# A change to a kernel

A Trainium2 kernel in raw Bass. Each change is traced through the code before it is run; then its result is given, and at the end why.

## The inputs

From the reference program:

~~~python
D_MODEL = 1024
BATCH = 1
SEQ = 256
DEPTH = 1
DEC_BATCH = 1
DEC_SEQ = 2048
PAST_LEN = 128
MIX_POOL = D_MODEL // 4
MIX_LRU = D_MODEL // 2
MIX_CONV = D_MODEL // 4
MIX_WIDTH = MIX_POOL + MIX_LRU + MIX_CONV
IN_COLS = MIX_POOL + 2 * MIX_LRU + 2 * MIX_CONV
POOL_WINDOWS = (2, 4, 8, 16)
POOL_GROUPS = len(POOL_WINDOWS)
POOL_GROUP_WIDTH = MIX_POOL // POOL_GROUPS
LRU_HEADS = 8
LRU_HEAD_DIM = MIX_LRU // LRU_HEADS
LRU_CONV_WIDTH = 4
RG_C = 8.0
CONV_WIDTH = 31
CONV_GROUPS = 4
N_EXPERTS = 16
CAPACITY_FACTOR = 2
D_FF_EXPERT = 11 * D_MODEL // 8
RMS_EPS = 1e-6
GN_EPS = 1e-5
kernel_name = 'hybrid_pool_rglru_conformer_ec_encoder'
~~~

The reference program's inputs, by name, type and shape:

~~~text
x_prompt: float32 [1, 256, 1024]
x_sample: float32 [1, 2048, 1024]
norm1_g: float32 [1, 1024]
w_in: float32 [1, 1024, 1792]
pool_w: float32 [1, 4, 64, 64]
pool_scale: float32 [1, 256]
lru_conv_w: float32 [1, 4, 512]
lru_conv_b: float32 [1, 512]
lru_wa: float32 [1, 2, 8, 64, 64]
lru_ba: float32 [1, 2, 512]
lru_wx: float32 [1, 2, 8, 64, 64]
lru_bx: float32 [1, 2, 512]
lru_lambda: float32 [1, 2, 512]
conv_dw_w: float32 [1, 31, 256]
conv_dw_b: float32 [1, 256]
conv_gn_g: float32 [1, 256]
conv_gn_b: float32 [1, 256]
conv_pw_w: float32 [1, 256, 256]
conv_pw_b: float32 [1, 256]
w_out: float32 [1, 1024, 1024]
norm2_g: float32 [1, 1024]
router_w: float32 [1, 1024, 16]
exp_w_gate: float32 [1, 16, 1024, 1408]
exp_w_up: float32 [1, 16, 1024, 1408]
exp_w_down: float32 [1, 16, 1408, 1024]
final_g: float32 [1024]
~~~

## The kernel

This version passes the check below. Parts that the changes do not touch are left out, as marked.

~~~python
from contextlib import ExitStack
import concourse.bass as bass
from concourse import mybir
F32 = mybir.dt.float32
F32R = mybir.dt.float32r
BF16 = mybir.dt.bfloat16
I32 = mybir.dt.int32
ALU = mybir.AluOpType
ACT = mybir.ActivationFunctionType
AX = mybir.AxisListType
P = 128
D = 1024
KD = D // P
SAMPLE, PROMPT = 2048, 256
T = SAMPLE + PROMPT
NT = T // P
ST = SAMPLE // P
PTL = PROMPT // P
E = 16
# ... lines 20 to 22 left out
CAP_P = 2 * PROMPT // E
SLOTS = CAP_S + CAP_P
PITCH = 320
BLK = 32
NB = SLOTS // BLK
NLRU = 4
RMS_EPS = 1e-6
GN_EPS = 1e-5
PAD = 16
ROW = PAD + SAMPLE + PAD + PROMPT + PAD
LO, HI = PAD, ROW - PAD
SEQ = [(PAD, SAMPLE), (PAD + SAMPLE + PAD, PROMPT)]
SEG = [(512 * s, PAD + 512 * s, 512) for s in range(SAMPLE // 512)] + [(SAMPLE, SEQ[1][0], PROMPT)]
NS = len(SEG)
C_IDENT, C_MEAN, C_TRI, C_ONES, C_SAME, C_IOTA = 0, 128, 256, 384, 512, 640
# ... lines 38 to 41 left out
C_PART = C_CAP + 2 * E
C_N = C_PART + 2
# ... lines 44 to 49 left out
V_LRU = V_PSC + 2
L_CW, L_CB, L_BA, L_BX, L_LAM, L_N = 0, 4, 5, 7, 9, 11
V_N = V_LRU + NLRU * L_N
LK = NLRU
# ... lines 54 to 59 stand in the diff
PER_SLOT = CHUNKS // RAW
PARTS = P // CAP_P
QD = D // PARTS
LATE = 4 * (4 * NT * E + 2 * 2 * E + 4 * NT + 6 * P) + 2 * (6 * NT * E + 3 * P) + 768
DIGITS = 10
GELU_K = 1.5957691216057308
def wait(eng, sem, value):
    if isinstance(value, int) and value <= 0:
        return
    eng.wait_ge(sem, value)
def apart(eng, passed):
    eng.sem_inc(passed, 1)
class Steps:
    def __init__(self, eng, sem):
        self.eng, self.sem, self.base, self.n = eng, sem, 0, 0
    def done(self, ins):
        ins.then_inc(self.sem, 1)
        self.n += 1
    def wait(self):
        self.eng.wait_ge(self.sem, self.base + self.n)
    def link(self, ins):
        self.done(ins)
        self.wait()
# ... lines 83 to 88 left out
def encoder_layer(nc, x, consts, vecs, norm1_g, w_in, pool_w, lru_wa, lru_wx, conv_pw_w, w_out,
                  norm2_g, router_w, w_gate, w_up, w_down, final_g, y):
    ctx = ExitStack()
    with ctx:
        sem_of = lambda name: ctx.enter_context(nc.semaphore(name))
        base = -(-nc.sbuf_base // 64) * 64
        limit = nc.sbuf_usable_end
        class Region:
            def __init__(self, at):
                self.at = at
            def take(self, name, shape, dt):
                size = 2 if dt == BF16 else 4
                for n in shape[1:]:
                    size *= n
                t = nc.alloc_sbuf_tensor_at(name, shape, dt, offset=self.at)
                self.at = -(-(self.at + size) // 32) * 32
                assert self.at <= limit, (name, self.at, limit)
                return t
        keep = Region(base)
        cst = keep.take("cst", [P, C_N], F32)
# ... lines 109 to 113 left out
        gain_a = keep.take("gain_a", [P, D], F32)
# ... lines 115 to 130 left out
        normT = lower.take("normT", [P, KD, T], F32)
        w_ring_at = lower.at
        w_ring = lower.take("w_ring", [P, 2, KD, P], F32)
        bd_w = lower.take("bd_w", [P, 4, P], F32)
        bd_pool = lower.take("bd_pool", [P, 2, P], F32)
        pw_sb = lower.take("pw_sb", [P, 2, 256], F32)
        rows_at = lower.at
# ... lines 138 to 147 stand in the diff
        slot_hi = late.take("slot_hi", [P, NT, E], I32)
        slot_lo = late.take("slot_lo", [P, NT, E], I32)
        gate_parts = late.take("gate_parts", [P, NT, E, 3], BF16)
# ... lines 151 to 198 left out
        x_h = s5.take("x_h", [P, KD, PITCH], F32R)
        x_l = s5.take("x_l", [P, KD, PITCH], F32R)
# ... lines 201 to 203 left out
        xT = s5.take("xT", [P, KD, SLOTS], F32)
# ... lines 205 to 212 left out
        search = Region(search_at)
        aff_t = search.take("aff_t", [P, T], F32)
        aff_rep = Region(search.at).take("aff_rep", [P, NT, P // E, E], F32)
        over_t = search.take("over_t", [P, T], BF16)
# ... lines 217 to 223 stand in the diff
        resid = nc.dram_tensor("resid", [T, D], F32, kind="Internal").ap()
        resid_parts = resid.rearrange("t (q n) -> (t q) n", n=QD)
        tokens = nc.dram_tensor("tokens", [T, D], F32, kind="Internal").ap()
        token_parts = tokens.rearrange("t (q n) -> (t q) n", n=QD)
        def turned(ap, first=0, count=KD):
            ap = ap.rearrange("p (q k i) -> p q k i", q=PARTS, k=KD)
# ... lines 230 to 232 left out
        def gain_of(v):
            return v.rearrange("(k q i) -> q k i", q=PARTS, k=KD)
        ident = cst[:, C_IDENT:C_IDENT + P]
        mean_w = cst[:, C_MEAN:C_MEAN + P]
        cst_ld, vec_ld = sem_of("cst_ld"), sem_of("vec_ld")
        passed = sem_of("passed")
        gain_a_ld, gain_b_ld = sem_of("gain_a_ld"), sem_of("gain_b_ld")
        bd_zeroed = sem_of("bd_zeroed")
# ... lines 241 to 249 stand in the diff
        seg_full, seg_out = sem_of("seg_full"), sem_of("seg_out")
        glu = sem_of("glu")
        conv_done = sem_of("conv_done")
# ... lines 253 to 283 left out
            ("oh_ready", "list_mm", "list_ready", "list_moved"))
        x_got = [sem_of(f"x_got{g}") for g in range(3)]
        x_turned, xh_done, xl_done = (sem_of(n) for n in ("x_turned", "xh_done", "xl_done"))
# ... lines 287 to 299 stand in the diff
            return rows[:, 7, (k % 4 - 2) * D:(k % 4 - 1) * D]
        W_USED0 = SPLIT
        REL0 = PER_REL = KF + KD
        HH0 = 2
        early_bank = lambda t, h: (NS + 2 * (t % E_PS) + h) % 8
        S3_TURN, S3_LOGIT = 5, 7
        def over_tiles(e, body, step=None, per=0):
# ... lines 307 to 317 left out
        def ring_tiles(e, body, step=None, per=0):
            for t in range(2):
                body(t, t, 0)
            with e.Fori(0, (NT - 2) // 4) as i:
                if step:
                    step.enter(i, per)
                for q in range(4):
                    body(4 * i + q + 2, (q + 2) % 4, i + (q + 2) // 4)
                if step:
                    step.leave((NT - 2) // 4)
        block = ctx.enter_context(nc.Block())
# ... lines 329 to 356 stand in the diff
                        for g, src in ((0, lru_wa), (1, lru_wx)):
                            e.dma_start(bd_w[64 * h:64 * h + 64, 2 * d + g, 64 * h:64 * h + 64],
                                        src[d, bass.ds(2 * l + h, 1), :, :].rearrange("a i j -> i (a j)")
# ... lines 360 to 379 left out
            e.wait_ge(seg_out, NS * (G_PM0 + 1))
            store_row(10, 0, 0)
            e.wait_ge(seg_out, NS * (G_PM1 + 1))
            store_row(11, 1, 1)
            e.wait_ge(seg_out, NS * (G_PW0 + 1))
            store_row(2, 6, 2)
            e.wait_ge(seg_out, NS * (G_PW1 + 1))
            store_row(4, 7, 3)
            with e.Fori(0, NLRU - 1) as l:
# ... lines 389 to 395 stand in the diff
                e.wait_ge(lru_out, l + 1)
                apart(e, passed)
                store_row(6, 2 + l, 4)
            def wo_load(*places):
                for n in places:
                    k = WO_ORDER[n]
                    if n < 2:
                        e.wait_ge(seg_full, NS * (G_LOOP + PER_L * (NLRU - 2) + 5 + n))
# ... lines 404 to 409 left out
            def early_mix(t):
                if t < 2:
                    e.wait_ge(seg_full, NS * (G_LOOP + PER_L * (NLRU - 2) + 6))
                elif t < E_IN:
                    e.wait_ge(seg_full, NS * (G_LOOP + PER_L * (NLRU - 1) + 4))
                else:
                    e.wait_ge(ei_lo, t - E_IN + 1)
                for half in range(2):
                    e.dma_start(e_in[t % E_IN][:, 2 * half:2 * half + 2, :],
                                mix_v[:, 6 * half:6 * half + 2, t * P:(t + 1) * P]).then_inc(ei_ld[t % E_IN], 16)
            def early_x(t):
                if t == 0:
                    e.wait_ge(bd_lo, NLRU)
                    e.wait_ge(seg_full, NS * (G_PW1 + 1))
                elif t < E_X:
                    e.wait_ge(seg_full, NS * (G_LOOP + PER_L * (NLRU - 1) + 4))
                else:
                    e.wait_ge(e_st[t % E_X], 16 * (t // E_X))
                e.dma_start(e_x[t % E_X][:], x_rows(t)).then_inc(ex_ld[t % E_X], 16)
# ... lines 429 to 431 left out
            def s3_load(t, p):
                wait(e, mi_lo, t - 1)
# ... lines 434 to 494 left out
            e.wait_ge(wo_lo, KD)
            for n in range(RAW):
                chunk_load(0, n)
            for q in range(PARTS):
                e.dma_start(gain_a[:, q * QD:(q + 1) * QD].rearrange("p (k i) -> p k i", k=KD),
                            gain_of(final_g)[q, :, :].partition_broadcast(P)).then_inc(gain_a_ld, 16)
# ... lines 501 to 510 left out
            def f_load(t, q):
                wait(e, f_y, t - 3)
                apart(e, passed)
                e.dma_start(fin_x[:, q, :], resid[bass.ds(t * P, P), :]).then_inc(fx_ld[q], 16)
            def f_store(t, p):
                e.wait_ge(f_y, t + 1)
                apart(e, passed)
                e.dma_start(y[bass.ds(t * P, P), :], fin_y[:, p, :]).then_inc(f_st[p], 16)
            for t in range(2):
                f_load(t, t)
            f_load(2, 2)
# ... lines 522 to 536 stand in the diff
        def _(pool):
            e = pool
            step = Steps(e, pool_step)
# ... lines 540 to 549 stand in the diff
            mid = slice(LO, HI)
            def gelu_cube(l):
                e.wait_ge(ge_arg, l + 1)
                e.tensor_tensor(rows[:, 6, mid], rows[:, 6, mid], rows[:, 8, mid], ALU.mult).then_inc(ge_out, 1)
            def gated(l, d):
                e.wait_ge(seg_out, NS * (G_LOOP + PER_L * l + 2 * d + 2))
# ... lines 556 to 565 left out
            def gather(nx):
                e.wait_ge(list_ready, nx + 1)
                if not (isinstance(nx, int) and nx == 0):
                    e.wait_ge(x_turned, 3 * nx)
# ... lines 570 to 574 left out
                for g in range(3):
                    e.wait_ge(x_got[g], 48 * nx + 48)
            def pool_expert(ex, last):
# ... lines 578 to 582 left out
                for c in range(NB):
                    e.wait_ge(y_out, NB * ex + c + 1)
                    apart(e, passed)
                    e.indirect_dma_start(resid_parts, bass.IndirectOffsetOnAxis(ap=idx_cur[:, c:c + 1], axis=0),
                                         y_rows[:, c, :], None, compute_op=ALU.add).then_inc(added, 16)
# ... lines 588 to 598 left out
        def _(act):
            e = act
            step = Steps(e, act_step)
            def rms(x_ap, junk, which, q, ready):
                one = slice(q, q + 1)
# ... lines 604 to 623 stand in the diff
            step.link(e.activation(sp[:, 0, :, :], lam, ACT.Abs))
            e.activation(sp[:, 1, :, :], sp[:, 0, :, :], ACT.Exp, scale=-1.0).then_inc(sp_ready, 1)
            def evac(g, row, func, between=(), **kw):
                for s, (t0, c0, n) in enumerate(SEG):
                    e.wait_ge(seg_full, NS * g + s + 1)
                    e.activation(rows[:, row, c0:c0 + n], ps[:, s, 0:n], func, **kw).then_inc(seg_out, 1)
                    for at, work in between:
                        if at == s:
                            work()
            V, C, S = (0, 3), (2, 4), (1, 5)
            def gn_square(i):
                for s, (t0, c0, n) in enumerate(SEG):
                    e.wait_ge(centred, NS * i + s + 1)
                    e.activation(rows[:, V[i], c0:c0 + n], rows[:, C[i], c0:c0 + n],
                                 ACT.Square).then_inc(squared, 1)
            def gn_scale(i):
                evac((G_VAR0, G_VAR1)[i], V[i], ACT.Ln, bias=GN_EPS)
                e.wait_ge(seg_out, NS * ((G_VAR0, G_VAR1)[i] + 1))
                e.activation(rows[:, V[i], LO:HI], rows[:, V[i], LO:HI], ACT.Exp, scale=-0.5
                             ).then_inc(gn_norm, 1)
            def gn_affine(i):
                g, b = vec[:, V_GNG + i:V_GNG + i + 1], vec[:, V_GNB + i:V_GNB + i + 1]
                e.wait_ge(gn_sil, i + 1)
                step.link(e.activation(rows[:, S[i], LO:HI], rows[:, C[i], LO:HI], ACT.Sigmoid,
                                       scale=g, bias=b))
                e.activation(rows[:, C[i], LO:HI], rows[:, C[i], LO:HI], ACT.Identity, scale=g, bias=b
                             ).then_inc(gn_aff, 1)
            def bd_high(l):
                e.wait_ge(bdw_ld, 16 * 8 * (l + 1))
                if not (isinstance(l, int) and l == 0):
                    e.wait_ge(seg_full, NS * (G_LOOP + PER_L * (l - 1) + 4))
                e.activation(bd_parts[:, 0, :, :], bd_w[:], ACT.Copy).then_inc(bd_hi, 1)
# ... lines 656 to 664 stand in the diff
            evac(G_P0, 10, ACT.Identity)
            evac(G_P1, 11, ACT.Identity)
            e.wait_ge(glu, 2)
            gn_square(0)
            evac(G_U, 7, ACT.Identity)
            gn_scale(0)
            evac(G_GT, 8, ACT.Identity, between=((0, lambda: gn_affine(0)), (3, lambda: gn_square(1))))
# ... lines 672 to 678 left out
            for i in range(2):
                e.wait_ge(gn_out, i + 1)
                evac(G_PW0 + i, C[i], ACT.Identity, bias=vec[:, V_PWB + i:V_PWB + i + 1],
                     between=((1, lambda: u_high(0)),) if i == 1 else ())
            for s in (2, 3):
                e.wait_ge(mix_st[s], 32)
            e.wait_ge(rows_zeroed, 7)
            e.wait_ge(sp_set, 2)
            def wo_high(*places):
                for n in places:
                    e.wait_ge(wo_ld[n % 4], 16 * (n // 4 + 1))
                    e.activation(wo_h[:, WO_ORDER[n], :], wo_in(n), ACT.Copy).then_inc(wo_hi, 1)
            def early_high(*tiles):
                for t in tiles:
# ... lines 693 to 695 left out
                    e.activation(e_h[t % E_MIX][:], e_in[t % E_IN][:], ACT.Copy).then_inc(ei_hi, 1)
            def lru_tile(l, last):
# ... lines 698 to 702 left out
                def gate(d, k):
                    off = (L_BA, L_BX)[k]
                    for s, (t0, c0, n) in enumerate(SEG):
                        e.wait_ge(seg_full, NS * (g0 + 2 * d + k) + s + 1)
                        e.activation(rows[:, 3 * d + k, c0:c0 + n], ps[:, s, 0:n], ACT.Sigmoid,
                                     bias=at(off + d)).then_inc(seg_out, 1)
# ... lines 709 to 773 left out
            for b in (1, 3):
                e.wait_ge(aff_turned, b + 1)
                e.activation(aff_t[:, 512 * b:512 * b + 512], ps[:, b, :], ACT.Copy).then_inc(aff_moved, 1)
# ... lines 777 to 782 left out
            def x_high(nx, g):
                e.wait_ge(x_turned, 3 * nx + 3)
                if not (isinstance(nx, int) and nx == 0):
                    e.wait_ge(w_used, W_USED0 + CHUNKS * (nx - 1) + 2 * KF)
                e.activation(x_h[:, 4 * g:4 * g + 4, 0:SLOTS], xT[:, 4 * g:4 * g + 4, :], ACT.Copy
                             ).then_inc(xh_done, 1)
# ... lines 789 to 794 left out
            def act_expert(ex, last):
                for n in range(CHUNKS):
# ... lines 797 to 805 left out
                    if 2 <= n <= 2 * KF and n % 2 == 0:
                        j = n // 2 - 1
                        e.wait_ge(rel, REL0 + PER_REL * ex + j + 1)
                        e.activation(h_h[:, j, 0:SLOTS], hid[:, j % 2, :], ACT.Copy).then_inc(hh_done, 1)
                    if ahead and n == 2 * KF:
                        high(ex, n + AHEAD)
                    if n in (2 * KF + 1, 2 * KF + 2) and not last:
                        x_high(ex + 1, n - 2 * KF - 1)
                scaled_rows(ex)
# ... lines 815 to 822 stand in the diff
            def f_tile(t, q, k):
                e.wait_ge(fx_ld[q], 16 * k + 16)
                rms(fin_x[:, q, :], fin_sq[:], 2, q, f_sd)
            ring_tiles(e, f_tile, step, 4)
        @block.tensor
# ... lines 828 to 862 stand in the diff
                    pairs = mats(s, t0, c0, n)
                    for m, (lhs, rhs) in enumerate(pairs):
# ... lines 865 to 875 stand in the diff
                                       start=k == 0, stop=k == KD - 1)
                    ins.then_inc(seg_full, 1)
                    for at, work in between:
# ... lines 879 to 885 stand in the diff
                for s in segs:
                    t0, c0, n = SEG[s]
                    q = NS * i + s
                    wait(e, centred, q - 2)
                    e.matmul(ps[:, 5 + q % 3, 0:n], mean_w, rows[:, (2, 4)[i], c0:c0 + n],
                             start=True, stop=True).then_inc(mean_full, 1)
            def var_of(i):
                for s, (t0, c0, n) in enumerate(SEG):
                    wait(e, seg_out, NS * ((G_VAR0, G_VAR1)[i] - 1) + s + 1)
# ... lines 895 to 902 stand in the diff
            z_first(G_U, 6)
            var_of(0)
            z_first(G_GT, 7, between=((0, lambda: mean_of(1, 0, 1, 2)), (1, lambda: mean_of(1, 3, 4))))
# ... lines 906 to 914 left out
            def lru_tile(l, last):
                e.wait_ge(bd_lo, l + 1)
                e.wait_ge(u_lo, l + 1)
                for d in range(2):
                    for k in range(2):
                        g = G_LOOP + PER_L * l + 2 * d + k
                        segments(g, lambda s, t0, c0, n: [
                            (bd_parts[:, a, 2 * d + k, :], u_parts[:, b, c0:c0 + n])
# ... lines 923 to 929 stand in the diff
            lru_tile(NLRU - 1, True)
            def early_half(t, h):
                cols = slice(512 * h, 512 * h + 512)
                if h == 0:
                    e.wait_ge(ei_lo, t + 1)
                    if t == 1:
                        e.wait_ge(seg_out, NS * (G_LOOP + PER_L * (NLRU - 1) + 4))
# ... lines 937 to 939 left out
                for m, k in enumerate(EARLY_K):
                    for lhs, rhs in ((e_l, wo_h), (e_h, wo_l), (e_h, wo_h)):
                        n += 1
                        ins = e.matmul(ps[:, early_bank(t, h), :], lhs[t % E_MIX][:, m, :], rhs[:, k, cols],
                                       start=n == 1, stop=n == 12)
                ins.then_inc(e_full, 1)
# ... lines 946 to 949 left out
            def out_half(t, p, h):
                cols = slice(512 * h, 512 * h + 512)
                n = 0
                for k in range(LK):
                    for lhs, rhs in ((mix_l, wo_h), (mix_h, wo_l), (mix_h, wo_h)):
                        n += 1
                        ins = e.matmul(ps[:, 1 + 2 * p + h, :], lhs[:, p, k, :], rhs[:, 2 + k, cols],
                                       start=n == 1, stop=n == 3 * LK)
                ins.then_inc(out_full, 1)
            def s3_turn(t, p):
                e.wait_ge(s3_hr, t + 1)
                wait(e, s3_eva, t)
                wait(e, s3_evd, t)
                src = lambda k: s3_h[:, p, k * P:(k + 1) * P]
                turn(S3_TURN, src, (0, 4))
                turn(S3_TURN + 1, src, (4, 8)).then_inc(s3_tr, 1)
            def s3_logits(t, p):
# ... lines 967 to 969 left out
                for k in range(KD):
                    ins = e.matmul(ps[:, S3_LOGIT, 0:E], s3_hT[:, p, k, :], router[:, k, :],
# ... lines 972 to 993 left out
            def count(mask):
                for c, tiles in ((0, range(ST)), (E, range(ST, NT))):
                    for t in tiles:
                        ins = e.matmul(ps[:, 7, c:c + E], ones_bf[:], mask[:, t, :],
                                       start=t == tiles[0], stop=t == tiles[-1])
                return ins
            for t in range(NT):
                if t in (0, 8):
                    e.wait_ge(aff_ready, 2 + t // 8)
                ins = e.transpose(ps[:, t // 4, t % 4 * P:t % 4 * P + P],
# ... lines 1004 to 1006 left out
            for n in range(DIGITS):
                e.wait_ge(th_ge, n + 1)
                e.matmul(ps[:, 6, 0:2], same_e[:], hit[:], start=True, stop=True).then_inc(th_cnt, 1)
            e.wait_ge(thr_ready, 2)
            for g in range(2):
                ins = e.transpose(ps[:, 6, g * E:(g + 1) * E], thr_row[:, g, :], cst[0:E, C_IDENT:C_IDENT + E])
            ins.then_inc(thr_wide, 1)
            def ranks(mask):
                e.matmul(ps[:, 6, 0:NT * E], tri_bf[:], mask[:].rearrange("p t e -> p (t e)"),
                         start=True, stop=False, skip_group_check=True)
                for first, end in ((0, ST), (ST, NT)):
                    for t in range(first, end - 1):
                        n = end - 1 - t
                        ins = e.matmul(ps[:, 6, (t + 1) * E:end * E].rearrange("p (t e) -> p t e", e=E),
# ... lines 1021 to 1028 left out
            def slot_list(nx):
                e.wait_ge(oh_ready, 2 * nx + 2)
                wait(e, list_ready, nx)
                for c, tiles, n in ((0, range(ST), NB - 1), (NB - 1, range(ST, NT), 1)):
                    for t in tiles:
                        ins = e.matmul(ps[:, 4, 5 * c:5 * c + 5 * n], onehot[:, t, :],
                                       placed[:, t, 0:n, :].rearrange("p c n -> p (c n)"),
                                       start=t == tiles[0], stop=t == tiles[-1])
                ins.then_inc(list_mm, 1)
            def pe_expert(ex, last):
                for n in range(CHUNKS):
                    e.wait_ge(lo_done, CHUNKS * ex + n + 1)
                    slot = n % SPLIT
                    wh = lambda k: w_h[:, slot, k * P:(k + 1) * P]
                    wl = lambda k: w_l[:, slot, k * P:(k + 1) * P]
                    if n < 2 * KF:
# ... lines 1045 to 1051 stand in the diff
                        for k in range(KD):
                            for lhs, rhs in ((wl, x_h), (wh, x_l), (wh, x_h)):
                                m += 1
                                ins = e.matmul(ps[:, bank, 0:SLOTS], lhs(k), rhs[:, k, 0:SLOTS],
                                               start=m == 1, stop=m == 3 * KD)
                    else:
                        dd = n - 2 * KF
                        bank = 2 + dd % 2
# ... lines 1060 to 1066 left out
                        for k in range(KF):
                            if dd == 0 and k == KF - 1:
                                e.wait_ge(hl_done, KF * ex + KF)
                            for lhs, rhs in ((wl, h_h), (wh, h_l), (wh, h_h)):
                                m += 1
                                ins = e.matmul(ps[:, bank, 0:SLOTS], lhs(k), rhs[:, k, 0:SLOTS],
                                               start=m == 1, stop=m == 3 * KF)
                    ins.then_inc(w_used, 1)
# ... lines 1075 to 1078 left out
                pe_expert(ex, ex == E - 1)
        @block.vector
        def _(dve):
            e = dve
# ... lines 1083 to 1108 stand in the diff
            e.tensor_copy(ones_bf[:], cst[:, C_ONES:C_ONES + P]).then_inc(bf_set, 1)
            e.tensor_copy(iota_bf[:], cst[:, C_IOTA:C_IOTA + BLK]).then_inc(bf_set, 1)
            e.tensor_copy(moving[:, :, 0:2], cst[:, C_ID:C_ID + 2 * NT].rearrange("p (t c) -> p t c", c=2)
                          ).then_inc(bf_set, 1)
# ... lines 1113 to 1133 left out
            def centre(i, *segs):
                for s in segs:
                    t0, c0, n = SEG[s]
                    q = NS * i + s
                    e.wait_ge(mean_full, q + 1)
                    seg = rows[:, C[i], c0:c0 + n]
# ... lines 1140 to 1145 stand in the diff
                tap = lambda k: vec[:, V_DW + 31 * i + k:V_DW + 31 * i + k + 1]
                step.link(e.tensor_scalar(rows[:, c, mid], rows[:, v, LO - 15:HI - 15], tap(0),
                                          vec[:, V_DWB + i:V_DWB + i + 1], ALU.mult, ALU.add))
                for k in range(1, 31):
                    ins = e.scalar_tensor_tensor(out=rows[:, c, mid], in0=rows[:, v, LO - 15 + k:HI - 15 + k],
                                                 scalar=tap(k), in1=rows[:, c, mid],
                                                 op0=ALU.mult, op1=ALU.add)
                    if k < 30:
                        step.link(ins)
                    else:
                        ins.then_inc(conv_done, 1)
# ... lines 1157 to 1161 left out
            def lru_conv(l):
# ... lines 1163 to 1165 left out
                for k in range(1, 4):
                    ins = e.scalar_tensor_tensor(out=c, in0=u[:, LO - 2 + k:HI - 2 + k], scalar=at(L_CW + k),
# ... lines 1168 to 1170 left out
                    else:
                        ins.then_inc(u_conv, 1)
# ... lines 1173 to 1178 left out
            def gn_mult(i):
                e.wait_ge(gn_norm, i + 1)
                e.wait_ge(centred, NS * (i + 1))
# ... lines 1182 to 1187 left out
            def pool_mix(i):
                half = slice(64, 128)
# ... lines 1190 to 1316 left out
            def s3_tile(t, p, k):
# ... lines 1318 to 1322 left out
                for h in range(2):
                    cols = slice(512 * h, 512 * h + 512)
# ... lines 1325 to 1366 left out
            for b in (0, 2, 4):
                cols = slice(512 * b, min(512 * b + 512, T))
# ... lines 1369 to 1419 left out
            e.tensor_tensor(chosen[:], chosen[:], over[:], ALU.add).then_inc(rk_in, 1)
# ... lines 1421 to 1427 left out
            def one_hots(nx):
                wait(e, list_mm, nx)
# ... lines 1430 to 1432 left out
                step.wait()
# ... lines 1434 to 1436 left out
                e.tensor_tensor(placed[:], slot_row[:].unsqueeze(3).to_broadcast(wide),
                                moving[:].unsqueeze(2).to_broadcast(wide), ALU.mult).then_inc(oh_ready, 1)
# ... lines 1439 to 1443 left out
            def read_list(nx):
                e.wait_ge(list_mm, nx + 1)
                wait(e, list_moved, 2 * nx)
# ... lines 1447 to 1450 left out
                step.link(e.scalar_tensor_tensor(out=idx_next[:], in0=list_tok[:], scalar=float(PARTS),
                                                 in1=cst[:, C_PART:C_PART + 1].to_broadcast([P, NB]),
                                                 op0=ALU.mult, op1=ALU.add))
                e.tensor_tensor(gate_next[:], list_tmp[:], list_sb[:, :, 4], ALU.add).then_inc(list_ready, 1)
            def x_turn(nx, g):
                e.wait_ge(x_got[g], 48 * nx + 48)
# ... lines 1457 to 1465 stand in the diff
                for n in range(CHUNKS):
                    ahead = not (last and n + AHEAD >= CHUNKS)
                    if ahead and n != 2 * KF:
                        low(ex, n + AHEAD)
                    if 2 <= n <= 2 * KF and n % 2 == 0:
                        j = n // 2 - 1
                        e.wait_ge(hh_done, HH0 + KF * ex + j + 1)
                        e.tensor_tensor(h_l[:, j, 0:SLOTS], hid[:, j % 2, :], h_h[:, j, 0:SLOTS].bitcast(F32),
                                        ALU.subtract).then_inc(hl_done, 1)
# ... lines 1475 to 1492 left out
                    if n >= 2 * KF:
# ... lines 1494 to 1497 left out
                        e.transpose(y_rows[:, :, BLK * dd:BLK * dd + BLK],
                                    ps[:, 2 + dd % 2, 0:SLOTS].rearrange("p (c n) -> p c n", n=BLK)
                                    ).then_inc(rel, 1)
            for p in range(2):
                e.wait_ge(tok_st[p], 16 * NT // 2)
                e.wait_ge(resid_st[p], 16 * NT // 2)
# ... lines 1504 to 1521 stand in the diff
                wait(e, f_st[p], 16 * before)
                for r in range(PARTS):
                    cols = slice(QD * r, QD * r + QD)
                    ins = e.scalar_tensor_tensor(out=fin_y[:, p, :].rearrange("p (k n) -> p k n", k=KD)[:, :, BLK * r:BLK * r + BLK],
                                                 in0=fin_x[:, q, cols].rearrange("p (k i) -> p k i", k=KD),
# ... lines 1527 to 1529 left out
                ins.then_inc(f_y, 1)
# ... lines 1531 to 1554 left out
    for half in range(2):
        c[:, C_PART + half] = p // CAP_P + PARTS * half
    return c
def kernel(**inputs):
# ... lines 1559 to 1562 left out
    cols = lambda v: v.reshape(-1, P).T
# ... lines 1564 to 1589 left out
~~~

## The check

Each version is built for the chip and then run in the instruction-level simulator with its race detector on. The run must end, and the outputs must be finite and agree with the reference within bounds. A version can fail by a data race, a semaphore race, a deadlock, NaN or inf, wrong values, a read of memory that it has not written, or a refusal by the build. The simulator fills memory that was never written with NaN and refuses most reads of bytes that still belong to an earlier tile.

## Change 1, to the kernel above

~~~diff
--- before.py
+++ after.py
@@ -54,6 +54,7 @@
 EARLY_K = [0, 1, 6, 7]
 WO_ORDER = EARLY_K + [2, 3, 4, 5]
 E_X, E_IN, E_MIX, E_PS = 3, 3, 3, 4
+N_X, N_SQ, N_LEAD = 6, 3, 6
 RAW, SPLIT = 6, 5
 AHEAD = SPLIT - 1
 CHUNKS = 2 * KF + KD
@@ -138,10 +139,15 @@
         rows = lower.take("rows", [P, 12, ROW], F32)
         u_parts = Region(rows_at + 4 * ROW * 10).take("u_parts", [P, 2, ROW], F32R)
         bd_parts = Region(gain_a_at).take("bd_parts", [P, 2, 4, P], F32R)
-        n1 = Region(rows_at + 4 * ROW * 9)
-        n1_x = n1.take("n1_x", [P, 4, D], F32)
-        n1_h = n1.take("n1_h", [P, 2, D], F32)
-        n1_sq = n1.take("n1_sq", [P, D], F32)
+        n1 = Region(rows_at + 4 * ROW * 7)
+        n1_x = n1.take("n1_x", [P, N_X, PARTS, QD], F32)
+        n1_h = n1.take("n1_h", [P, 2, PARTS, QD], F32)
+        n1_sq = n1.take("n1_sq", [P, N_SQ, PARTS, QD], F32)
+        n1_ss = n1.take("n1_ss", [P, NT, PARTS], F32)
+        n1_dev = n1.take("n1_dev", [P, NT, PARTS], F32)
+        n1_rstd = n1.take("n1_rstd", [P, NT, PARTS], F32)
+        same_tok = n1.take("same_tok", [P, PARTS, BLK], F32)
+        tok_sum = n1.take("tok_sum", [P, BLK], F32)
         late_at = (limit - LATE) // 64 * 64
         late = Region(late_at)
         aff = late.take("aff", [P, NT, E], F32)
@@ -217,7 +223,7 @@
         assert search.at <= raw_at, (search.at, raw_at)
         s6 = Region(keep.at)
         fin_x = s6.take("fin_x", [P, 4, D], F32)
-        fin_y = s6.take("fin_y", [P, 2, D], F32)
+        fin_y = s6.take("fin_y", [P, 4, D], F32)
         fin_sq = s6.take("fin_sq", [P, D], F32)
         ps = ctx.enter_context(nc.psum_tensor("ps", [P, 8, 512], F32))
         mixed = nc.dram_tensor("mixed", [D, T], F32, kind="Internal").ap()
@@ -241,9 +247,10 @@
         bdp_ld = sem_of("bdp_ld")
         bdw_ld = sem_of("bdw_ld")
         act_step, dve_step, pool_step = sem_of("act_step"), sem_of("dve_step"), sem_of("pool_step")
-        n1_xld = [sem_of(f"n1_xld{q}") for q in range(4)]
+        ident_ld, same_set, glu_sig = sem_of("ident_ld"), sem_of("same_set"), sem_of("glu_sig")
+        n1_xld = [sem_of(f"n1_xld{q}") for q in range(N_X)]
+        n1_squared, n1_stat = sem_of("n1_squared"), sem_of("n1_stat")
         n1_sd, n1_hr, n1_tr = sem_of("n1_sd"), sem_of("n1_hr"), sem_of("n1_tr")
-        n1_eva, n1_evd = sem_of("n1_eva"), sem_of("n1_evd")
         sp_ready, sp_set, bf_set = sem_of("sp_ready"), sem_of("sp_set"), sem_of("bf_set")
         rows_zeroed = sem_of("rows_zeroed")
         w_ld = [sem_of(f"w_ld{p}") for p in range(2)]
@@ -287,13 +294,15 @@
         y_out, added, rows_free = sem_of("y_out"), sem_of("added"), sem_of("rows_free")
         fx_ld = [sem_of(f"fx_ld{p}") for p in range(4)]
         f_sd, f_y = sem_of("f_sd"), sem_of("f_y")
-        f_st = [sem_of(f"f_st{p}") for p in range(2)]
+        f_st = [sem_of(f"f_st{p}") for p in range(4)]
         (G_A0, G_G0, G_A1, G_G1, G_P0, G_P1, G_U, G_VAR0, G_GT, G_VAR1, G_PM0, G_PM1, G_PW0, G_PW1,
          G_LOOP) = range(15)
         PER_L = 6
         FIRST_W = [10, 12, 11, 13, 0, 1, 2, 6]
         FIRST_G = [G_A0, G_G0, G_A1, G_G1, G_P0, G_P1, G_U, G_GT]
         x_rows = lambda t: x[bass.ds(t * P, P), :]
+        n1_stat_at = lambda t: ps[:, NS - 1, PROMPT + PARTS * t:PROMPT + PARTS * t + PARTS]
+        g0_bank = lambda s: NS + s % 3
         def wo_in(k):
             if k % 4 < 2:
                 return w_ring[:, k % 4, :, :].rearrange("p k n -> p (k n)")
@@ -329,28 +338,39 @@
         @block.sync
         def _(sp_eng):
             e = sp_eng
-            w_tile = lambda c: w_in.rearrange("(k p) n -> p k n", p=P)[:, :, bass.ds(c * P, P)]
+            def w_tile_load(n, c, sem):
+                for q in range(PARTS):
+                    e.dma_start(w_ring[BLK * q:BLK * q + BLK, n, :, :],
+                                w_in[QD * q:QD * q + QD, bass.ds(c * P, P)].rearrange("(k i) n -> i k n", i=BLK)
+                                ).then_inc(sem, 16)
             def w_load(n, c):
-                if n >= 2:
+                if n == 2:
+                    e.wait_ge(seg_full, 2 * NS - 1)
+                elif n > 2:
                     e.wait_ge(seg_full, NS * (FIRST_G[n - 2] + 1))
-                e.dma_start(w_ring[:, n % 2, :, :], w_tile(c)).then_inc(w_ld[n % 2], 16)
-            def n1_load(t, q):
-                wait(e, n1_hr, t - 3)
-                apart(e, passed)
-                e.dma_start(n1_x[:, q, :], x_rows(t)).then_inc(n1_xld[q], 16)
-            n1_load(0, 0)
-            e.dma_start(gain_a[:], norm1_g.partition_broadcast(P)).then_inc(gain_a_ld, 16)
-            e.dma_start(cst[:], consts).then_inc(cst_ld, 16)
+                w_tile_load(n % 2, c, w_ld[n % 2])
+            def n1_load(t):
+                if t >= N_X:
+                    e.wait_ge(n1_hr, PARTS * (t - N_X + 1))
+                for q in range(PARTS):
+                    e.dma_start(n1_x[BLK * q:BLK * q + BLK, t % N_X, :, :],
+                                x_rows(t)[:, QD * q:QD * q + QD].rearrange("(c n) f -> n c f", n=BLK)
+                                ).then_inc(n1_xld[t % N_X], 16)
+            n1_load(0)
+            e.dma_start(cst[:, 0:P], consts[:, 0:P]).then_inc(ident_ld, 16)
+            for q in range(PARTS):
+                e.dma_start(gain_a[BLK * q:BLK * q + BLK, 0:QD],
+                            norm1_g[QD * q:QD * q + QD].partition_broadcast(BLK)).then_inc(gain_a_ld, 16)
             for t in range(1, 4):
-                n1_load(t, t)
+                n1_load(t)
+            w_load(0, FIRST_W[0])
+            n1_load(4)
+            n1_load(5)
+            w_load(1, FIRST_W[1])
+            e.dma_start(cst[:, P:C_N], consts[:, P:C_N]).then_inc(cst_ld, 16)
             e.dma_start(vec[:], vecs).then_inc(vec_ld, 16)
-            for n in range(2):
-                w_load(n, FIRST_W[n])
-            for t in (4, 5):
-                n1_load(t, t % 4)
-            with e.Fori(0, (NT - 6) // 4) as i:
-                for q in range(4):
-                    n1_load(4 * i + 6 + q, (q + 2) % 4)
+            for t in range(N_X, NT):
+                n1_load(t)
             def bd_load(l):
                 for d in range(2):
                     for h in range(2):
@@ -389,7 +409,7 @@
                 for n, c in ((0, 3 + l), (1, 7 + l)):
                     e.wait_ge(seg_full, NS * (G_LOOP + PER_L * l - 1 + n))
                     apart(e, passed)
-                    e.dma_start(w_ring[:, n, :, :], w_tile(c)).then_inc(w_ld[n], 16)
+                    w_tile_load(n, c, w_ld[n])
                 e.wait_ge(seg_full, NS * (G_LOOP + PER_L * l + 4))
                 apart(e, passed)
                 bd_load(l + 1)
@@ -522,15 +542,16 @@
             f_load(3, 3)
             with e.Fori(0, NT // 4 - 1) as i:
                 for q in range(4):
-                    f_store(4 * i + q, q % 2)
+                    f_store(4 * i + q, q)
                     f_load(4 * i + q + 4, q)
             for t in range(NT - 6, NT - 4):
-                f_store(t, t % 2)
+                f_store(t, t % 4)
                 f_load(t + 4, t % 4)
             for t in range(NT - 4, NT):
-                f_store(t, t % 2)
+                f_store(t, t % 4)
+            for p in range(4):
+                e.wait_ge(f_st[p], 16 * len(range(p, NT, 4)))
             for p in range(2):
-                e.wait_ge(f_st[p], 16 * NT // 2)
                 e.wait_ge(resid_st[p], 16 * NT // 2)
                 e.wait_ge(tok_st[p], 16 * NT // 2)
         @block.gpsimd
@@ -540,10 +561,10 @@
             e.memset(bd_w[:], 0.0).then_inc(bd_zeroed, 1)
             e.memset(bd_pool[:], 0.0).then_inc(bd_zeroed, 1)
             for c in (0, PAD + SAMPLE, ROW - PAD):
-                e.memset(rows[:, 0:9, c:c + PAD], 0.0).then_inc(rows_zeroed, 1)
+                e.memset(rows[:, 0:7, c:c + PAD], 0.0).then_inc(rows_zeroed, 1)
             e.wait_ge(n1_tr, NT)
             for c in (0, PAD + SAMPLE, ROW - PAD):
-                e.memset(rows[:, 9:12, c:c + PAD], 0.0).then_inc(rows_zeroed, 1)
+                e.memset(rows[:, 7:12, c:c + PAD], 0.0).then_inc(rows_zeroed, 1)
             e.wait_ge(gn_out, 2)
             e.wait_ge(seg_full, NS * (G_PW1 + 1))
             e.memset(rows[:, 0:6, PAD + SAMPLE:PAD + SAMPLE + PAD], 0.0).then_inc(rows_zeroed, 1)
@@ -604,20 +625,36 @@
                 step.link(e.activation(junk, x_ap, ACT.Square, accum_out=ssq[:, which, one]))
                 e.activation(sdev[:, which, one], ssq[:, which, one], ACT.Sqrt, bias=RMS_EPS,
                              scale=1.0 / D).then_inc(ready, 1)
-            def n1_evac(t, p):
-                e.wait_ge(n1_tr, t + 1)
-                apart(e, passed)
-                e.activation(normT[:, 0:4, bass.ds(t * P, P)],
-                             ps[:, 4 + 2 * p, :].rearrange("p (k n) -> p k n", n=P), ACT.Identity
-                             ).then_inc(n1_eva, 1)
-            def n1_tile(t, q, k):
-                p = q % 2
-                e.wait_ge(n1_xld[q], 16 * k + 16)
-                rms(n1_x[:, q, :], n1_sq[:], 0, q, n1_sd)
-                if not (isinstance(t, int) and t == 0):
-                    n1_evac(t - 1, 1 - p)
-            ring_tiles(e, n1_tile, step, 4)
-            n1_evac(NT - 1, 1)
+            def n1_squares(t):
+                e.wait_ge(n1_xld[t % N_X], 16 * PARTS * (t // N_X + 1))
+                for c in range(PARTS):
+                    e.activation(n1_sq[:, t % N_SQ, c, :], n1_x[:, t % N_X, c, :], ACT.Square,
+                                 accum_out=n1_ss[:, t, c:c + 1]).then_inc(n1_squared, 1)
+            def n1_root(t):
+                e.wait_ge(n1_stat, t + 1)
+                e.activation(n1_dev[:, t, :], n1_stat_at(t), ACT.Sqrt, bias=RMS_EPS, scale=1.0 / D
+                             ).then_inc(n1_sd, 1)
+            def first_evac(g, s, func=ACT.Identity):
+                t0, c0, n = SEG[s]
+                e.wait_ge(seg_full, 2 * s + g + 1)
+                e.activation(rows[:, g, c0:c0 + n], ps[:, g0_bank(s) if g else s, 0:n], func).then_inc(seg_out, 1)
+            e.wait_ge(rows_zeroed, 3)
+            for t in range(2):
+                n1_squares(t)
+                n1_root(t)
+            n1_squares(2)
+            for t in range(2, NT):
+                if t + 1 < NT:
+                    n1_squares(t + 1)
+                n1_root(t)
+                if t >= 7 and t % 2 == 1:
+                    first_evac((t - 7) // 2 % 2, (t - 7) // 4)
+            done = SEG[NS - 2][1]
+            e.wait_ge(seg_out, 2 * NS - 4)
+            e.activation(rows[:, 1, PAD:done], rows[:, 1, PAD:done], ACT.Sigmoid).then_inc(glu_sig, 1)
+            for s in range(NS - 2, NS):
+                first_evac(0, s)
+                first_evac(1, s, ACT.Sigmoid)
             e.wait_ge(cst_ld, 16)
             e.wait_ge(vec_ld, 16)
             lam = vec[:, V_LRU:V_LRU + NLRU * L_N].rearrange("p (l n) -> p l n", n=L_N)[:, :, L_LAM:L_LAM + 2]
@@ -656,9 +693,6 @@
             def u_high(l):
                 e.wait_ge(u_conv, l + 1)
                 e.activation(u_parts[:, 0, LO:HI], rows[:, 9, LO:HI], ACT.Copy).then_inc(u_hi, 1)
-            e.wait_ge(rows_zeroed, 3)
-            evac(G_A0, 0, ACT.Identity)
-            evac(G_G0, 1, ACT.Sigmoid)
             evac(G_A1, 3, ACT.Identity)
             e.wait_ge(glu, 1)
             evac(G_G1, 1, ACT.Sigmoid)
@@ -815,8 +849,10 @@
             e.wait_ge(out_full, 2 * NT)
             for m in range(AHEAD):
                 high(0, m)
-            for g in range(2):
-                x_high(0, g)
+            for g in range(3):
+                cols = slice(3 * BLK * g, 3 * BLK * g + 3 * BLK)
+                e.wait_ge(x_turned, g + 1)
+                e.activation(x_h[:, :, cols], xT[:, :, cols], ACT.Copy).then_inc(xh_done, 1)
             with e.Fori(0, E - 1) as ex:
                 act_expert(ex, False)
             act_expert(E - 1, True)
@@ -828,35 +864,36 @@
         def _(pe):
             e = pe
             e.sem_inc(w_used, W_USED0)
-            e.wait_ge(cst_ld, 16)
             def turn(bank, src, cols=(0, 4)):
                 for k in range(*cols):
                     c = (k - cols[0]) * P
                     ins = e.transpose(ps[:, bank, c:c + P], src(k), ident)
                 return ins
-            def n1_tile(t, p, k):
-                e.wait_ge(n1_hr, t + 1)
-                wait(e, n1_eva, t - 1)
-                wait(e, n1_evd, t - 1)
-                src = lambda k: n1_h[:, p, k * P:(k + 1) * P]
-                turn(4 + 2 * p, src, (0, 4))
-                turn(5 + 2 * p, src, (4, 8)).then_inc(n1_tr, 1)
-            for t in range(2):
-                n1_tile(t, t, 0)
-            with e.Fori(0, NS - 1) as s:
-                for q in range(4):
-                    n1_tile(4 * s + q + 2, q % 2, 0)
-                    if q == 2:
-                        wait(e, n1_eva, 4 * s + 4)
-                        wait(e, n1_evd, 4 * s + 4)
-                        e.wait_ge(w_ld[0], 16)
-                        for k in range(KD):
-                            ins = e.matmul(ps[:, bass.ds(s, 1), :].rearrange("p a n -> p (a n)"),
-                                           w_ring[:, 0, k, :], normT[:, k, bass.ds(512 * s, 512)],
-                                           start=k == 0, stop=k == KD - 1)
-                        ins.then_inc(seg_full, 1)
-            e.wait_ge(n1_eva, NT)
-            e.wait_ge(n1_evd, NT)
+            def n1_stat_of(t):
+                e.wait_ge(n1_squared, PARTS * (t + 1))
+                e.matmul(n1_stat_at(t), same_tok[:].rearrange("p a n -> p (a n)"), n1_ss[:, t, :],
+                         start=True, stop=True).then_inc(n1_stat, 1)
+            def first_piece(s, g, half):
+                t0, c0, n = SEG[s]
+                bank = g0_bank(s) if g else s
+                if g and s == 3:
+                    e.wait_ge(seg_out, 2)
+                if half == 0 and g == 0:
+                    e.wait_ge(n1_tr, min(4 * s + 4, NT))
+                if half == 0 and s == 0:
+                    e.wait_ge(w_ld[g], 16 * PARTS)
+                for k in range(4 * half, 4 * half + 4):
+                    ins = e.matmul(ps[:, bank, 0:n], w_ring[:, g, k, :], normT[:, k, t0:t0 + n],
+                                   start=k == 0, stop=k == KD - 1)
+                if half == 1:
+                    ins.then_inc(seg_full, 1)
+            e.wait_ge(same_set, 1)
+            for t in range(N_LEAD):
+                n1_stat_of(t)
+            for n in range(4 * NS):
+                first_piece(n // 4, n // 2 % 2, n % 2)
+                if N_LEAD + n < NT:
+                    n1_stat_of(N_LEAD + n)
             def segments(g, mats):
                 for s, (t0, c0, n) in enumerate(SEG):
                     wait(e, seg_out, NS * (g - 1) + s + 1)
@@ -865,11 +902,9 @@
                         ins = e.matmul(ps[:, s, 0:n], lhs, rhs, start=m == 0, stop=m == len(pairs) - 1)
                     ins.then_inc(seg_full, 1)
                 return ins
-            def z_tile(g, n_tile, between=(), done=0):
+            def z_tile(g, n_tile, between=()):
                 slot = n_tile % 2 if isinstance(n_tile, int) else n_tile[1]
                 for s, (t0, c0, n) in enumerate(SEG):
-                    if s < done:
-                        continue
                     wait(e, seg_out, NS * (g - 1) + s + 1)
                     for k in range(KD):
                         ins = e.matmul(ps[:, s, 0:n], w_ring[:, slot, k, :], normT[:, k, t0:t0 + n],
@@ -879,7 +914,7 @@
                         if at == s:
                             work()
             def z_first(g, n, between=()):
-                e.wait_ge(w_ld[n % 2], 16 * (n // 2 + 1))
+                e.wait_ge(w_ld[n % 2], 16 * PARTS * (n // 2 + 1))
                 z_tile(g, n, between)
             def mean_of(i, *segs):
                 e.wait_ge(conv_done, i + 1)
@@ -895,8 +930,8 @@
                     e.wait_ge(squared, NS * i + s + 1)
                     e.matmul(ps[:, s, 0:n], mean_w, rows[:, (0, 3)[i], c0:c0 + n],
                              start=True, stop=True).then_inc(seg_full, 1)
-            z_tile(G_A0, 0, done=NS - 1)
-            for n, g in ((1, G_G0), (2, G_A1), (3, G_G1), (4, G_P0)):
+            e.wait_ge(cst_ld, 16)
+            for n, g in ((2, G_A1), (3, G_G1), (4, G_P0)):
                 z_first(g, n)
             mean_of(0, 0, 1, 2)
             z_first(G_P1, 5, between=((2, lambda: mean_of(0, 3, 4)),))
@@ -923,7 +958,7 @@
                             for a, b in ((1, 0), (0, 1), (0, 0))])
                 if not last:
                     for n in range(2):
-                        e.wait_ge(w_ld[n], 16 * (4 + l + 1))
+                        e.wait_ge(w_ld[n], 16 * PARTS * (4 + l + 1))
                         z_tile(G_LOOP + PER_L * l + 4 + n, (l, n))
             with e.Fori(0, NLRU - 1) as l:
                 lru_tile(l, False)
@@ -1045,7 +1080,7 @@
                         j = n // 2
                         bank = 2 * (j % 2) + n % 2
                         if n == 0:
-                            e.wait_ge(xl_done, 2 * ex + 2)
+                            e.wait_ge(xl_done, 2 * ex + 3)
                         if n % 2 == 0:
                             e.wait_ge(rel, REL0 + PER_REL * ex + (j - 1 if j >= 2 else 2 * j - 2))
                         m = 0
@@ -1083,26 +1118,33 @@
             step = Steps(e, dve_step)
             e.sem_inc(rel, REL0)
             e.sem_inc(hh_done, HH0)
-            e.wait_ge(gain_a_ld, 16)
+            e.wait_ge(ident_ld, 16)
+            step.link(e.tensor_reduce(tok_sum[:], ident.rearrange("p (a n) -> p n a", n=BLK), AX.X, ALU.add))
+            e.tensor_copy(same_tok[:], tok_sum[:].unsqueeze(1).to_broadcast([P, PARTS, BLK])).then_inc(same_set, 1)
+            e.wait_ge(gain_a_ld, 16 * PARTS)
             def normed(out, x_ap, gain, which, q, before):
                 one = slice(q, q + 1)
                 step.link(e.reciprocal(rstd[:, which, one], sdev[:, which, one]))
                 before()
                 return e.scalar_tensor_tensor(out=out, in0=x_ap, scalar=rstd[:, which, one], in1=gain[:],
                                               op0=ALU.mult, op1=ALU.mult)
-            def n1_evac(t, p):
-                e.wait_ge(n1_tr, t + 1)
-                e.tensor_copy(normT[:, 4:8, bass.ds(t * P, P)],
-                              ps[:, 5 + 2 * p, :].rearrange("p (k n) -> p k n", n=P)).then_inc(n1_evd, 1)
-            def n1_tile(t, q, k):
-                p = q % 2
+            def n1_turn(t):
+                e.wait_ge(n1_hr, PARTS * (t + 1))
+                e.transpose(normT[:, :, t * P:(t + 1) * P].rearrange("p k (c n) -> p c k n", n=BLK),
+                            n1_h[:, t % 2, :, :].rearrange("p c (k i) -> p c k i", i=BLK)).then_inc(n1_tr, 1)
+            for t in range(NT):
                 e.wait_ge(n1_sd, t + 1)
-                normed(n1_h[:, p, :], n1_x[:, q, :], gain_a, 0, q,
-                       lambda: wait(e, n1_tr, t - 1)).then_inc(n1_hr, 1)
-                if not (isinstance(t, int) and t == 0):
-                    n1_evac(t - 1, 1 - p)
-            ring_tiles(e, n1_tile, step, 4)
-            n1_evac(NT - 1, 1)
+                step.done(e.reciprocal(n1_rstd[:, t, :], n1_dev[:, t, :]))
+                if t:
+                    n1_turn(t - 1)
+                step.wait()
+                if t >= 2:
+                    e.wait_ge(n1_tr, t - 1)
+                for c in range(PARTS):
+                    e.scalar_tensor_tensor(out=n1_h[:, t % 2, c, :], in0=n1_x[:, t % N_X, c, :],
+                                           scalar=n1_rstd[:, t, c:c + 1], in1=gain_a[:, 0:QD],
+                                           op0=ALU.mult, op1=ALU.mult).then_inc(n1_hr, 1)
+            n1_turn(NT - 1)
             e.wait_ge(cst_ld, 16)
             e.wait_ge(vec_ld, 16)
             e.tensor_copy(tri_bf[:], cst[:, C_TRI:C_TRI + P]).then_inc(bf_set, 1)
@@ -1140,6 +1182,8 @@
                     e.tensor_tensor(seg, seg, ps[:, 5 + q % 3, 0:n], ALU.subtract).then_inc(centred, 1)
             for i in range(2):
                 e.wait_ge(seg_out, NS * (2 * i + 2))
+                if i == 0:
+                    e.wait_ge(glu_sig, 1)
                 v, c = V[i], C[i]
                 e.tensor_tensor(rows[:, v, mid], rows[:, v, mid], rows[:, 1, mid], ALU.mult).then_inc(glu, 1)
                 e.wait_ge(glu, i + 1)
@@ -1457,9 +1501,14 @@
                 e.transpose(xT[:, :, 3 * BLK * g:3 * BLK * g + 3 * BLK].rearrange("p k (c n) -> p c k n", n=BLK),
                             gathered[:, 3 * g:3 * g + 3, :].rearrange("p c (k i) -> p c k i", i=BLK)
                             ).then_inc(x_turned, 1)
+            def first_low(g):
+                cols = slice(3 * BLK * g, 3 * BLK * g + 3 * BLK)
+                e.wait_ge(xh_done, g + 1)
+                e.tensor_tensor(x_l[:, :, cols], xT[:, :, cols], x_h[:, :, cols].bitcast(F32),
+                                ALU.subtract).then_inc(xl_done, 1)
             def x_low(nx, g):
                 ks = slice(4 * g, 4 * g + 4)
-                e.wait_ge(xh_done, 2 * nx + g + 1)
+                e.wait_ge(xh_done, 2 * nx + g + 2)
                 e.tensor_tensor(x_l[:, ks, 0:SLOTS], xT[:, ks, :], x_h[:, ks, 0:SLOTS].bitcast(F32),
                                 ALU.subtract).then_inc(xl_done, 1)
             def dve_expert(ex, last):
@@ -1504,18 +1553,20 @@
             one_hots(0)
             read_list(0)
             low(0, 3)
-            for g in range(3):
-                x_turn(0, g)
-            for g in range(2):
-                x_low(0, g)
+            x_turn(0, 0)
+            x_turn(0, 1)
+            first_low(0)
+            x_turn(0, 2)
+            first_low(1)
+            first_low(2)
             with e.Fori(0, E - 1) as ex:
                 step.enter(ex, KF + 8)
                 dve_expert(ex, False)
                 step.leave(E - 1)
             dve_expert(E - 1, True)
-            e.wait_ge(gain_a_ld, 80)
+            e.wait_ge(gain_a_ld, 16 * 2 * PARTS)
             def f_tile(t, q, k):
-                p, before = q % 2, 2 * k + q // 2
+                p, before = q, k
                 e.wait_ge(f_sd, t + 1)
                 one = slice(q, q + 1)
                 step.link(e.reciprocal(rstd[:, 2, one], sdev[:, 2, one]))
~~~

### Trace

1. The diff in order.
   - Adds N_X=6, N_SQ=3, N_LEAD=6.
   - Moves the n1 region from row 9 to row 7 of `rows`, with new `n1_ss`, `n1_dev`, `n1_rstd`, `same_tok`, `tok_sum`.
   - `fin_y` goes to 4 slots and `f_st` to 4 semaphores.
   - New semaphores `ident_ld`, `same_set`, `glu_sig`, `n1_squared`, `n1_stat`; `n1_eva`/`n1_evd` go.
   - `n1_stat_at(t)` lies in PSUM bank NS-1=4, columns 256+4t; `g0_bank` gives banks 5..7.
   - SP: weight tiles, x tiles and the gain each take four DMAs; `cst` is split in two.
   - Pool: pad memsets are split at row 7.
   - Act: squares, roots, early evacuations, sigmoid in place.
   - PE: statistic matmuls interleaved with the pieces of groups 0 and 1.
   - DVE: block transposes into `normT`.
   - Expert 0: x split in three column groups.
   - Final norm: `p, before = q, k`; the gain wait becomes 128.

2. Does n1 fit? 24576 + 8192 + 12288 + 3·288 + 512 + 128 = 46560 bytes. Rows 7 to 11 hold 5·9408 = 47040. It fits and leaves rows 0 and 1 free. The memset of `rows[:, 7:12, ...]` waits `n1_tr` NT=18, behind root 17, statistic 17 and all squares. Closed. Readers of row 7 pads lie in left-out lines.

3. Is the feature layout consistent? x puts token 32c+n, feature 256q+32k+i, at partition 32q+n. The 32×32 block transpose puts it at partition 32q+i, `normT[:, k, 32c+n]`. `w_tile_load` puts weight row 256q+32k+i at partition 32q+i, index k. The gain slice for group q is `norm1_g[256q:...]`. All agree, in the LRU loop too, which uses the same loader. The Trainium skill's VectorE page states that the DVE transpose works in 32×32 blocks, as used here.

4. Are the statistics right? `tok_sum[p,n]` is 1 where n = p%32; `same_tok` repeats it over four groups. The matmul sums the four partitions sharing p%32, thus a token's 1024 squares. `same_set` orders PE behind DVE and, through DVE, behind `ident_ld`. All operands are fp32. Correct.

5. Semaphore totals. `w_ld[n%2]`: 64 per load; z_first n=2 waits 128, and loop l waits 64·(5+l). `w_load(2)` waits `seg_full` 9: completions run s0g0, s0g1, ..., s4g0=9, so slot 0 is free. Load 3 waits 10. `n1_xld`: tile 0 waits 64, tile 6 waits 128, tile 17 waits 192. `gain_a_ld`: 64, then 128. All are met exactly.

6. Can the interleave deadlock? PE issues statistics 0..5, then piece n=0, which waits `n1_tr` 4; DVE turns tile 3 after `n1_sd` 5, needing statistic 4. Act at t=7 needs statistic 7 (after n=1) and `seg_full` 1 (n=1). Middle trip: n=8 waits `n1_tr` 12, thus root 12, statistic 12 (after n=6). At t=13 the evacuation wants `seg_full` 4, from n=7. End: n=11 is followed by statistic 17; n=12 needs `n1_tr` 16, thus root 16; n=16 needs `n1_tr` 18. No cycle.

7. Are buffers reused safely? `n1_sq` slot t%3: squares(t+3) follows root(t+1), which waited `n1_stat` t+2, so squares(t) have completed. `n1_h` slot t%2 waits `n1_tr` t-1, thus turn t-2. Load t≥6 waits `n1_hr` 4(t-5). These close.

8. Are piece banks free? Group 1, s=3 uses bank 5 and waits `seg_out` 2, the evacuation s0g1. Group 1, s=4 uses bank 6 without its own wait, but `n1_tr` 18 implies root 17, later on Act than evacuation s1g1 at t=13, and that activation has finished by the FIFO chain. Bank 4 for s=4 also follows root 17. G_A1 segment s waits `seg_out` 6+s; bank s was emptied at count 2s+1, at most 9 for s=4, which waits 10. Closed.

9. Is bank 4 safe between statistics and roots? Act's order is squares0, root0, squares1, root1, squares2, squares3, root2, squares4, root3. `root(2)` waits `n1_stat` 3 and reads `ps[:, 4, 264:268]`. PE's `n1_stat_of(3)` waits only `n1_squared` 16, the end of squares(3), and writes `ps[:, 4, 268:272]`. Squares(3) stand directly before root(2) on Act. Nothing makes statistic 3 wait for root 2, nor root 2 for statistic 3.

10. Do the different columns save it? The bytes are disjoint, so the stored values are intact. The bank and all four quadrants are the same, however. The Trainium skill's PSUM page says that a TensorE write and a ScalarE read in one bank × quadrant at once raise a collision even at disjoint columns, and that guards must go by bank. For t=0 and t=1 Act's order protects the pair: squares(1) come after root(0). From t=2 on it does not: after squares(t+1) both sides are released, and later statistics 6+n have no wait on `n1_sd` either. The conflict recurs.

11. The sigmoid: `done` = 16+1536 = 1552; segments 0 to 2 of row 1 after `seg_out` 6, six evacuations at t=7..17. Segments 3 and 4 get it on evacuation. DVE waits 10 and `glu_sig`. Closed.

12. Expert 0: `xh_done` reaches 3; `x_low(1, 0)` waits 4, `pe_expert` 1 waits 5 on `xl_done`. The first DVE/Act exchange advances group by group. Final: slot q, count k=t//4; totals 5,5,4,4 stores match `range(p, NT, 4)`. The lines gating s6 reuse are left out.

13. Weighing: layout, counts and progress hold. The one open fault is step 9: PE writes bank 4 while Act may read it, unordered, starting with statistic 3 against root 2. It precedes any output. The remaining doubt is whether the detector judges by bank or by bytes. The forecast is a PSUM bank conflict, reported as a data race.

Verdict before the run: it fails with a data race (chance of passing: 38 in 100).

### Result

The version failed with a data race.

~~~text
PsumBankConflict: PSUM bank conflict (core 0): PE WRITE(ps) and the earlier Activation READ(ps) both use PSUM bank 4, partitions 0-31, and nothing orders them: the earlier instruction is Activation instruction #19 and engine PE is only synchronized with Activation instructions through #18.
Prior Instruction I-1413 : ACT Activation wait:S[n1_stat]>=3 out=[dt.float32@n1_dev_82_set+8:[[72, 128], [1, 4]]] in=[dt.float32@ps_set+2312:[[4096, 128], [1, 4]], 0.000001, 0.0009765625, 0] func=ActivationFunctionType.Sqrt  update:S[n1_sd]++1
Current Instruction I-2666 :  PE Matmult wait:S[n1_squared]>=16 out=[dt.float32@ps_set+2316:[[4096, 128], [1, 4]]] in=[dt.float32@n1_ss_81_set+12:[[72, 128], [1, 4]], dt.float32@same_tok_84_set:[[128, 128], [1, 128]]] start_tensor_calc=True stop_tensor_calc=True tile_size=(128, 128) tile_position=(0, 0)  update:S[n1_stat]++1
~~~

## Trying a fix

Step 9 found this: Activation #19 is root(2), reading bank 4 after `n1_stat` 3, and I-2666 is statistic 3, waiting only `n1_squared` 16. Each statistic must wait for the preceding root through `n1_sd`. One wait in `n1_stat_of` covers lead and interleaved statistics.

~~~diff
--- before.py
+++ after.py
@@ -872,4 +872,5 @@
             def n1_stat_of(t):
                 e.wait_ge(n1_squared, PARTS * (t + 1))
+                wait(e, n1_sd, t)
                 e.matmul(n1_stat_at(t), same_tok[:].rearrange("p a n -> p (a n)"), n1_ss[:, t, :],
                          start=True, stop=True).then_inc(n1_stat, 1)
~~~

Statistic t now follows root(t-1), while root(t) already follows statistic t, so bank 4 has one user at a time. No cycle arises: statistic 6+n follows piece n, and the evacuation at t=7+2j needs only piece 2j+1, issued before statistic 7+2j. Piece 12 still finds statistic 17 issued. The main risk is a later fault hidden by this early stop, such as a row 7 pad read resting on left-out lines. Chance of passing: 77 in 100.

The patched version passed the check.

The run confirms that ordering statistic t behind root t-1 clears the conflict and that none of the simulator's checks found a later fault; the patched version was not run on a chip. The patch cures the fault and adds only the order that one shared bank needs. Statistics 3 to 17 can no longer start before the preceding root has finished, and a piece queued behind one of them on PE waits with it; statistics 1 and 2 were already ordered so by Act's queue. The feared row 7 fault did not show.

## Why change 1 failed

The deciding rule is in the Trainium skill's PSUM page: two engines must be ordered per bank and quadrant, even at disjoint columns. The old kernel summed the squares with `accum_out` on Act, with no PSUM. Its PE turns alternated bank pairs and waited `n1_eva`/`n1_evd` t-1.

On a chip, by that page, an actual overlap raises `PSUM_COLLISION` and can corrupt the read. Overlap on a chip was not run.

The trace in hindsight. The forecast was right, by the right cause. Steps 9 and 10 decided it, and both hold. Step 13's doubt whether the detector judges by bank or bytes is settled: by bank. Steps 2 and 12 left row 7 pad readers and s6 reuse to left-out lines. The patched version keeps the layout, expert 0 and final norm changes, and in its run the simulator found no fault there.

To carry over. When a change packs results into a PSUM bank that two engines use, check that any two accesses from different engines to the same bank and quadrant are ordered, one way or the other; a wait for an instruction's own input may not give that order, and disjoint columns do not help.
